# A change to a kernel

A Trainium2 kernel in Tile. Each change is traced through the code before it is run; then its result is given, and at the end why.

## The inputs

From the reference program:

~~~python
D_MODEL = 2048
BATCH = 1
SEQ = 256
DEPTH = 1
GRID_W = 64
CTX_LEN = 256
EPS = 1e-6
ATT_HEADS = 16
ATT_KV_HEADS = 4
ATT_GROUP = ATT_HEADS // ATT_KV_HEADS
ATT_HEAD_DIM = 128
ATT_WIDTH = ATT_HEADS * ATT_HEAD_DIM
ATT_KV_WIDTH = ATT_KV_HEADS * ATT_HEAD_DIM
WINDOW = 128
Q_BLOCK = 128
ROPE_BASE = 10000.0
HG_HEADS = 16
HG_EXPAND = 128
HG_HEAD_V = 128
HG_FDIM = HG_HEADS * HG_EXPAND
HG_VDIM = HG_HEADS * HG_HEAD_V
CHUNK = 64
LB_REST_INIT = 1.5
N_BRANCH = 2
OFF_ATT_Q = 0
OFF_ATT_K = OFF_ATT_Q + ATT_WIDTH
OFF_ATT_V = OFF_ATT_K + ATT_KV_WIDTH
OFF_ATT_G = OFF_ATT_V + ATT_KV_WIDTH
OFF_HG_Q = OFF_ATT_G + ATT_WIDTH
OFF_HG_FF = OFF_HG_Q + HG_FDIM
OFF_HG_FB = OFF_HG_FF + HG_FDIM
OFF_HG_I = OFF_HG_FB + HG_FDIM
OFF_HG_G = OFF_HG_I + HG_VDIM
OFF_MERGE = OFF_HG_G + HG_VDIM
IN_COLS = OFF_MERGE + N_BRANCH * D_MODEL
kernel_name = 'hybrid_hgrn2_swa_sink_block'
_drawn_inputs = setup_inputs
def setup_inputs(seed: int = 0) -> dict:
    key = jax.random.key(seed)
    ks = jax.random.split(key, 17)
    f32 = jnp.float32
    nrm = lambda k, shape: jax.random.normal(k, shape, dtype=f32)
    return {
        'x': nrm(ks[0], (BATCH, SEQ, D_MODEL)),
        'c': nrm(ks[1], (BATCH, D_MODEL)),
        'ctx': nrm(ks[2], (BATCH, CTX_LEN, D_MODEL)),
        'c_ctx': nrm(ks[3], (D_MODEL,)),
        'w_ada': nrm(ks[4], (DEPTH, D_MODEL, 3 * D_MODEL)) * (0.5 * D_MODEL ** -0.5),
        'b_ada': nrm(ks[5], (DEPTH, 3 * D_MODEL)) * 0.02,
        'norm_gain': 1.0 + 0.02 * nrm(ks[6], (DEPTH, D_MODEL)),
        'w_in': nrm(ks[7], (DEPTH, D_MODEL, IN_COLS)) * D_MODEL ** -0.5,
        'b_merge': nrm(ks[8], (DEPTH, N_BRANCH, D_MODEL)) * 0.02,
        'lb_logits_fwd': (0.1 * nrm(ks[9], (DEPTH + 1, HG_FDIM))).at[-1].add(LB_REST_INIT),
        'lb_logits_bwd': (0.1 * nrm(ks[10], (DEPTH + 1, HG_FDIM))).at[-1].add(LB_REST_INIT),
        'hgrn_norm_gain': 1.0 + 0.02 * nrm(ks[11], (DEPTH, HG_VDIM)),
        'w_o_hgrn': nrm(ks[12], (DEPTH, HG_VDIM, D_MODEL)) * HG_VDIM ** -0.5,
        'sink_logits': nrm(ks[13], (DEPTH, ATT_HEADS)) * 0.5,
        'w_o_attn': nrm(ks[14], (DEPTH, ATT_WIDTH, D_MODEL)) * ATT_WIDTH ** -0.5,
        'w_out': nrm(ks[15], (DEPTH, D_MODEL, D_MODEL)) * D_MODEL ** -0.5,
        'final_norm_gain': 1.0 + 0.02 * nrm(ks[16], (D_MODEL,)),
    }
def setup_inputs(seed=0):
    import zlib
    import numpy as np
    out = dict(_drawn_inputs(seed))
    spreads = {}
    factors = {'ctx': 6.502,
     'c_ctx': 3.121,
     'b_ada': 5.965,
     'norm_gain': 8.0,
     'b_merge': 21.596,
     'lb_logits_fwd': 2.936,
     'lb_logits_bwd': 2.984,
     'hgrn_norm_gain': 39.943,
     'sink_logits': 8.0,
     'final_norm_gain': 8.418}
    for name, (base, spread) in spreads.items():
        noise = np.random.default_rng([zlib.crc32(name.encode()), seed]).standard_normal(out[name].shape)
        drawn = base * np.exp(spread * noise) if base else spread * noise
        out[name] = jnp.asarray(drawn.astype(out[name].dtype))
    for name, factor in factors.items():
        out[name] = (out[name] * factor).astype(out[name].dtype)
    return out
~~~

## The kernel

This version passes the check below. Parts that the changes do not touch are left out, as marked.

~~~python
from contextlib import ExitStack
import concourse.bass as bass
import concourse.tile as tile
from concourse import mybir
from concourse._compat import with_exitstack
F32 = mybir.dt.float32
F32R = mybir.dt.float32r
U8 = mybir.dt.uint8
AF = mybir.ActivationFunctionType
ALU = mybir.AluOpType
PSUM = bass.MemoryType.PSUM
P = 128
D = 2048
T = 256
KT = D // P
HD = 128
EPS = 1e-6
NEG = -3.0e38
PRIO = 100000
C_Q, C_K, C_V, C_G = 0, 2048, 2560, 3072
C_HQ, C_FF, C_FB, C_HI, C_HG = 5120, 7168, 9216, 11264, 13312
C_MA, C_MB = 15360, 17408
K_ID = 0
K_COS = 128
K_SIN = K_COS + 2 * HD
K_TRI = K_SIN + 2 * HD
K_END = K_TRI + 2 * P
LEVELS = (1, 2, 4, 8, 16)
@with_exitstack
def block_kernel(ctx: ExitStack, tc: tile.TileContext, x, c, cx, c_ctx, w_ada, b_ada, norm_gain, w_in,
# ... lines 31 to 33 left out
    def pl(name, bufs=1, **kw):
        return tc.tile_pool(name=name, bufs=bufs, **kw)
    few = ctx.enter_context(pl("few", side="right"))
    fp = ctx.enter_context(pl("fp", side="right"))
    pad = ctx.enter_context(pl("pad"))
    base = ctx.enter_context(pl("base"))
    wp = ctx.enter_context(pl("wp"))
    pj = ctx.enter_context(pl("pj", 4, space=PSUM))
    ps = ctx.enter_context(pl("ps", 1, space=PSUM))
    dram = ctx.enter_context(pl("dram", space=bass.MemoryType.DRAM))
    def row_bcast(src, n):
        return bass.AP(src.tensor, src.offset, [[0, P], [1, n]])
    def wload(w, row0, nk, col0, ncol, rp=None):
        raw = (rp or wp).tile([P, 1024], F32, tag="raw", name="raw", bufs=8 if rp else 5)
        rv = raw[:, : len(col0) * nk * ncol].rearrange("p (g k c) -> p g k c", g=len(col0), k=nk)
        for g, co in enumerate(col0):
            nc.sync.dma_start(rv[:, g], w[row0: row0 + nk * P, co: co + ncol].rearrange("(k p) c -> p k c", p=P))
        return raw, rv
    last_lo = [None]
    def wchunk(w, row0, nk, col0, ncol):
        cl = col0 if isinstance(col0, tuple) else (col0,)
        raw, rv = wload(w, row0, nk, cl, ncol)
        h = wp.tile([P, 1024], F32R, tag="wh", name="wh", bufs=3)
        lo = wp.tile([P, 1024], F32R, tag="wl", name="wl", bufs=3)
        n = len(cl) * nk * ncol
        with tc.high_priority(PRIO):
            act.activation(h[:, :n], raw[:, :n], AF.Copy)
            last_lo[0] = dve.tensor_tensor(lo[:, :n], raw[:, :n], h[:, :n].bitcast(F32), op=ALU.subtract).ins
        parts = [(h[:, g * nk * ncol: (g + 1) * nk * ncol].rearrange("p (k c) -> p k c", k=nk),
                  lo[:, g * nk * ncol: (g + 1) * nk * ncol].rearrange("p (k c) -> p k c", k=nk)) for g in range(len(cl))]
        return parts if isinstance(col0, tuple) else parts[0]
    def mm3(o, s, m, first, last):
        pe.matmul(o, s[0], m[0], start=first, stop=False)
        pe.matmul(o, s[0], m[1], start=False, stop=False)
        pe.matmul(o, s[1], m[0], start=False, stop=last)
    def mm_high_first(parts):
        for o, s, m, first, _ in parts:
            pe.matmul(o, s[0], m[0], start=first, stop=False)
            pe.matmul(o, s[1], m[0], start=False, stop=False)
        for o, s, m, _, last in parts:
            pe.matmul(o, s[0], m[1], start=False, stop=last)
    def bank(name="pj"):
        return pj.tile([P, 512], F32, tag="pj", name=name)
    def proj_tok_g(w, col0, src, toks):
        banks = [bank() for _ in toks]
        for k0 in range(0, KT, 2):
            h, lo = wchunk(w, k0 * P, 2, col0, 512)
            mm_high_first([(banks[i], src(k0 + j, t), (h[:, j, :], lo[:, j, :]), k0 + j == 0, k0 + j == KT - 1)
                           for j in range(2) for i, t in enumerate(toks)])
            yield len(toks) * 6 * 512
        return banks
    def result(g):
        while True:
            try:
                next(g)
            except StopIteration as e:
                return e.value
    def proj_tok(*a):
        return result(proj_tok_g(*a))
    def proj_col_chunk(banks, ch, k0, ntok, nk=4, j0=0):
        h, lo = ch
        for i in range(2):
            cs = slice(i * P, (i + 1) * P)
            for j in range(j0, j0 + nk):
                kt = k0 + j
                mm3(banks[i][:, :ntok], (h[:, j, cs], lo[:, j, cs]), (xH[:, kt, :ntok], xL[:, kt, :ntok]),
                    kt == 0, kt == KT - 1)
    def proj_col_g(w, col0):
        banks = [bank() for _ in range(2)]
        for k0 in range(0, KT, 4):
            proj_col_chunk(banks, wchunk(w, k0 * P, 4, col0, 256), k0, 512)
            yield 24 * 512
        return banks
    def proj_col_x_g(w, col0):
        banks = [bank() for _ in range(2)]
        for k0 in range(0, KT, 4):
            h, lo = wchunk(w, k0 * P, 4, col0, 256)
            parts = [(banks[i], slice(i * P, (i + 1) * P), j) for j in range(4) for i in range(2)]
            for o, cs_, j in parts:
                pe.matmul(o.rearrange("p (a t) -> p a t", a=2), h[:, j, cs_], xHL[:, :, k0 + j, :T],
                          start=k0 + j == 0, stop=False)
            for o, cs_, j in parts:
                pe.matmul(o[:, :T], lo[:, j, cs_], xH[:, k0 + j, :T], start=False, stop=k0 + j == KT - 1)
            yield 24 * T
        return banks
    def halves_sum(bank_, tag, bufs):
        o = base.tile([P, 512], F32, tag=tag, name="hsum", bufs=bufs)
        act.activation(o[:, :T], bank_[:, T:], AF.Copy)
        dve.tensor_tensor(o[:, :T], bank_[:, :T], o[:, :T], op=ALU.add)
        return o[:, :T]
    cs = few.tile([P, K_END], F32, name="cs")
    ident = cs[:, K_ID: K_ID + P]
    mk = pad.tile([P, len(LEVELS), 32], U8, name="mk")
    crow = pad.tile([48, P], F32, name="crow")
    pad.tile([P, 88], F32, name="space0")
    mhalf = pad.tile([P, 8], F32, name="mhalf")
    pool.memset(mhalf, -0.5)
    xHL = base.tile([P, 2, KT, 512], F32R, tag="xHL", name="xHL")
    xH, xL = xHL[:, 0], xHL[:, 1]
    cols = pad.tile([P, P], F32, name="cols")
    lbc = pad.tile([P, 4, 16], F32, name="lbc")
    turn = [0]
    def alt():
        turn[0] ^= 1
        return f"al{turn[0] + 1}"
    def rstd_of(ss, n, rs):
        w = ss.shape[1]
        pool.tensor_scalar(rs, ss, 1.0 / n, EPS, op0=ALU.mult, op1=ALU.add)
        pool.tensor_tensor(rs, rs, mhalf[:, :w], op=ALU.pow)
    def x_st(kt, t):
        sl = slice(t * P, (t + 1) * P)
        return xH[:, kt, sl], xL[:, kt, sl]
    def gate_chunk(acc, g, k0):
        cc = cg[:, k0: k0 + 1]
        if k0 == 0:
            dve.tensor_scalar(acc, wg, cc, None, op0=ALU.mult)
        else:
            dve.scalar_tensor_tensor(acc, wg, cc, acc, op0=ALU.mult, op1=ALU.add)
    def gate_end(acc, g):
        tq = ps.tile([P, 512], F32, tag="o" if g == 2 else "tp", name="tqg")
        for q in range(4):
            pe.transpose(tq[:, q * P: (q + 1) * P], acc[:, q * P: (q + 1) * P], ident)
        red = pad.tile([P, 4], F32, tag="redg", name="redg")
        dve.tensor_reduce(red, tq.rearrange("p (q k) -> p q k", q=4), mybir.AxisListType.X, ALU.add)
        gv = gcol[:, 4 * g: 4 * g + 4]
        dve.tensor_tensor(gv, red, gv, op=ALU.add)
    def forget(banks, d, h0, F):
        for i in range(2):
            sg = base.tile([P, 512], F32, tag="sm", name="sg", bufs=3)
            act.activation(sg, banks[i], AF.Sigmoid)
            dve.tensor_scalar(F[:, i, :], sg, lbc[:, 2 + d, h0 + i: h0 + i + 1],
                              lbc[:, d, h0 + i: h0 + i + 1], op0=ALU.mult, op1=ALU.add)
    cg = pad.tile([P, KT], F32, name="cg")
    gcol = few.tile([P, KT], F32, name="gcol")
    few.tile([P, 16], F32, name="space1")
    gate_rows = dram.tile([KT, P], F32, name="gate_rows")
    F_dr = [[dram.tile([P, 1024], F32, name=f"F{d}_{n}") for n in range(8)] for d in range(2)]
    v_dr = [[dram.tile([P, 1024], F32, name=f"v{g}_{t}") for t in range(2)] for g in range(4)]
    hg_dr = [dram.tile([P, 1024], F32, name=f"hg{g}") for g in range(4)]
    ma_dr = [dram.tile([P, 1024], F32, name=f"ma{n}") for n in range(4)]
    mb_dr = [dram.tile([P, 1024], F32, name=f"mb{n}") for n in range(4)]
    kv_dr = [[dram.tile([P, 1024], F32, name=f"kv{i}_{t}") for t in range(2)] for i in range(2)]
    qr_dr = [dram.tile([P, 1024], F32, name=f"qr{j}") for j in range(4)]
    q_dr = [[dram.tile([P, 1024], F32, name=f"q{j}_{z}") for z in range(2)] for j in range(4)]
    ag_dr = [dram.tile([P, 1024], F32, name=f"ag{j}") for j in range(4)]
    FIRST = (("F0", 2), ("F1", 1), ("F0", 2))
    with pl("st", reuse_waits="tile") as st:
        acc0 = fp.tile([P, 2, 512], F32, tag="acc", name="acc0")
        cT = acc0[:, 1, :].rearrange("p (k r) -> p k r", r=32)
        mod = st.tile([P, 2, KT, 2], F32, name="mod")
        rows = st.tile([48, P], F32, name="rows")
        rows2 = st.tile([80, P], F32, name="rows2")
        csig = st.tile([32, P], F32, name="csig")
        ssx = st.tile([P, 4], F32, name="ssx")
        ssy = st.tile([P, 4, 4], F32, name="ssy")
        rsx = st.tile([P, 4], F32, name="rsx")
        st.tile([P, 32], F32, name="space")
        X = st.tile([P, 4, D], F32, name="X")
        rv = lambda a: a.rearrange("(r p) -> r p", p=P)
        with tc.high_priority(3 * PRIO):
# ... lines 194 to 201 left out
            tp = ps.tile([P, 512], F32, tag="tp", name="tp")
# ... lines 203 to 209 left out
        tp = ps.tile([P, 512], F32, tag="tp", name="tp")
# ... lines 211 to 213 left out
        dgx = base.tile([P, 512], F32, tag="bb", name="dgx", bufs=2)
        ones = base.tile([P, 512], F32, tag="bb", name="onesx", bufs=2)[:, :P]
        pool.memset(ones, 1.0)
        rsb = acc0[:, 0, :]
        def turn_x(i):
            for n in range(4):
                junk = base.tile([P, 512], F32, tag="sm", name="junk", bufs=3)
# ... lines 221 to 239 left out
        def spread_rs():
            pr_ = ps.tile([P, 512], F32, tag="al2", name="prs")
            pe.matmul(pr_, ones, dgx, start=True, stop=True)
            with tc.high_priority(2 * PRIO):
                act.activation(rsb, pr_, AF.Copy)
        def modulation(k, n):
            w = n * P
            pa = ps.tile([P, 512], F32, tag="al1", name="pa")
            for k0 in range(0, KT, 4):
                rv_ = st.tile([P, 2, 4, 256], F32, tag="raw", name="raw", bufs=4)[:, :, :, :w]
# ... lines 250 to 256 left out
            part = base.tile([P, 512], F32, tag="bb", name="part", bufs=2)
# ... lines 258 to 263 left out
            tq = ps.tile([P, 512], F32, tag="tp", name="tq")
            for q in range(2 * n):
                pe.transpose(tq[:, q * P: (q + 1) * P], part[:, q * P: (q + 1) * P], ident)
            red = st.tile([P, 4, 2], F32, tag="red", name="red", bufs=2)
# ... lines 268 to 275 left out
        def halves(t):
            return [t[:, i * T: (i + 1) * T].rearrange("p (a t) -> p a t", a=2) for i in range(2)]
        rsh = halves(rsb)
        def modulate(kt, between=None, behind=None):
            xm = base.tile([P, 512], F32, tag="sm", name="xm", bufs=3)
# ... lines 281 to 296 left out
        def bounds():
            tb = ps.tile([P, 512], F32, tag="tp", name="tp")
# ... lines 299 to 301 left out
            lm = st.tile([P, 2, 16], F32, name="lm")
            le = st.tile([P, 2, 2, 16], F32, name="le")
# ... lines 304 to 311 left out
        def first_loads(u, k, n):
            raws[u] = [wload(w_in, k * P, n, (co,), nc_)[0][:, : n * nc_] for co, nc_ in ((C_FF, 512), (C_FB, 256))]
        def first_highs(u, n):
            tg, nb = FIRST[u % 3]
            f = [wp.tile([P, 1024], F32R, tag=tg_, name=tg_, bufs=3)[:, : n * 512] for tg_ in ("wh", "wl")]
            qt = fp.tile([P, 2, 512], F32R, tag=tg, name="wq", bufs=nb)
            q = [qt[:, r, : n * 256] for r in range(2)]
            for hl, raw in zip((f, q), raws[u]):
                act.activation(hl[0], raw, AF.Copy)
            fv = [a.rearrange("p (k c) -> p k c", k=n) for a in f]
            chunks[u] = [[a[:, :, :256] for a in fv], [a.rearrange("p (k c) -> p k c", k=n) for a in q],
                         [a[:, :, 256:] for a in fv]]
            return [lambda hl=hl, raw=raw: dve.tensor_tensor(hl[1], raw, hl[0].bitcast(F32), op=ALU.subtract)
                    for hl, raw in zip((f, q), raws[u])]
# ... lines 326 to 334 left out
                def with_low(b):
                    for o, hw, lw in parts[b]:
                        pe.matmul(o, hw, xL[:, kt, :], start=False, stop=last)
# ... lines 338 to 353 left out
        def take(g, n):
            for _ in range(n):
                next(g, None)
        def rest(n):
            idle = ps.tile([P, 512], F32, tag="tp", name="idle")
            for q in range(n):
                pe.transpose(idle[:, (q % 4) * P: (q % 4 + 1) * P], ident, ident)
        UNITS = [(k, 2) for k in range(0, KT, 2)]
# ... lines 362 to 368 left out
        with tc.manual_schedule(engines={mybir.EngineType.PE, mybir.EngineType.SP, mybir.EngineType.Activation,
# ... lines 370 to 381 left out
            first = [(bank(), bank()), (bank(), bank()),
                     tuple(ps.tile([P, 512], F32, tag=tg, name="pf") for tg in ("o", "al2"))]
            plan = {0: 2, 2: 3, 3: 9}
            for u, (k, n) in enumerate(UNITS):
# ... lines 386 to 394 left out
                for i, _ in enumerate(first_pieces(first, u, k, n)):
                    take(after, plan.get(i, 0))
                    if i == 3 and u + 1 < len(UNITS):
                        first_loads(u + 1, *UNITS[u + 1])
        with tc.manual_schedule(engines={mybir.EngineType.PE, mybir.EngineType.SP}):
            for b, (d, h0) in enumerate(((0, 0), (1, 0), (0, 2))):
                tg, nb = FIRST[b]
                ff = fp.tile([P, 2, 512], F32, tag=tg, name="ff", bufs=nb)
# ... lines 403 to 406 left out
        mkf = wp.tile([P, 1024], F32, tag="raw", name="mkf", bufs=5)[:, : 32 * len(LEVELS)]
# ... lines 408 to 410 left out
    def bank8():
        i = turn8[0] % 8
        turn8[0] += 1
        return bank() if i < 4 else ps.tile([P, 512], F32, tag=("tp", "o", "al1", "al2")[i - 4], name="pm")
    def half(a, h):
        return a.rearrange("p (a h t) -> p a h t", a=2, h=2)[:, :, h, :]
    def pairs_of(a):
        return a.rearrange("p (a t) -> p a t", a=2)
    def run(g):
        for _ in g:
            pass
    def output_gate(g):
        bg = yield from proj_tok_g(w_in, C_HG + 512 * g, x_st, range(2))
        for t in range(2):
            sg = base.tile([P, 512], F32, tag="sm", name="sgg", bufs=3)
            act.activation(sg, bg[t], AF.Sigmoid)
            dve.tensor_tensor(sg, bg[t], sg, op=ALU.mult)
            nc.gpsimd.dma_start(hg_dr[g][:, t * 512: (t + 1) * 512], sg)
    def gates():
        def fetch(g, k0):
            nc.gpsimd.dma_start(wg, w_ada[k0 * P: (k0 + 1) * P, 4096 + 512 * g: 4608 + 512 * g])
        fetch(0, 0)
        yield
        for g in range(4):
            for k0 in range(KT):
                gate_chunk(accT[:, 0, :], g, k0)
                if (g, k0) != (3, KT - 1):
                    fetch(g + (k0 + 1) // KT, (k0 + 1) % KT)
                yield
            gate_end(accT[:, 0, :], g)
        yield
        tg = ps.tile([P, 512], F32, tag="tp", name="tgr")
        pe.transpose(tg[:KT, :P], gcol, ident)
        grow_ = base.tile([P, 512], F32, tag="sm", name="grow", bufs=3)
        act.activation(grow_[:KT, :P], tg[:KT, :P], AF.Copy)
        nc.gpsimd.dma_start(gate_rows, grow_[:KT, :P])
    with pl("sp", reuse_waits="tile") as sp:
        S = sp.tile([P, 2, 4, 8, T], F32R, name="S")
        t_at = [0]
        def tmp():
            t_at[0] ^= 1
            return sp.tile([P, 1024], F32, tag="T", name="T") if t_at[0] else \
                fp.tile([P, 1024], F32, tag="acc", name="T")
        def token_sums(g):
            def a(h, kh):
                return [X[:, 8 * kh + 4 * g: 8 * kh + 4 * g + 4, :].rearrange("p k (a h t) -> p k a h t", a=2, h=2)
                        [:, :, :, h, :].bitcast(F32) for X in (xH, xL)]
            def v(t):
                return t.rearrange("p (k a t) -> p k a t", k=4, a=2)
            def put(i, t):
                ks = slice(4 * g, 4 * g + 4)
                dst = [S[:, z, i, ks, :].rearrange("p k t -> p (k t)") for z in range(2)]
                act.activation(dst[0], t, AF.Copy)
                dve.tensor_tensor(dst[1], t, dst[0].bitcast(F32), op=ALU.subtract)
            def step(out, x_, y_, op):
                dve.tensor_tensor(out, x_, y_, op=op)
# ... lines 467 to 479 left out
        def sums(i):
            return lambda k: S[:, :, i, k, :].rearrange("p z (a t) -> p z a t", a=2)
        def sides(h, kh):
            return lambda k: xHL[:, :, 8 * kh + k, :].rearrange("p z (a h t) -> p z a h t", a=2, h=2)[:, :, :, h, :]
        ORDER = ((0, "b11", sides(0, 0)), (1, "t1", sums(0)), (2, "t2", sums(1)), (3, "b22", sums(3)),
                 (4, "t3", sums(2)), (5, "b21", sides(0, 1)), (6, "t4", sides(1, 1)))
        def combos(b):
            def sub(o, x_, y_):
                with tc.high_priority(PRIO):
                    dve.tensor_tensor(o, x_, y_, op=ALU.subtract)
# ... lines 490 to 501 left out
        def two(src):
            h = wp.tile([P, 1024], F32R, tag="wh", name="wh", bufs=3)
            lo = wp.tile([P, 1024], F32R, tag="wl", name="wl", bufs=3)
            with tc.high_priority(PRIO):
                act.activation(h, src, AF.Copy)
                dve.tensor_tensor(lo, src, h.bitcast(F32), op=ALU.subtract)
            return h, lo
        def quad_col(d, h0):
# ... lines 510 to 514 left out
            sg = [base.tile([P, 512], F32, tag="sm", name="sg", bufs=3) for _ in range(2)]
            s15 = fp.tile([P, 2, 512], F32, tag="F1", name="s15")
            su = None
            def joined(m, s, dst):
                dve.tensor_tensor(s, m, s, op=ALU.add)
                dve.tensor_tensor(dst, pairs_of(s[:, :T]), pairs_of(s[:, T:]), op=ALU.add)
            for (i, _, mv), src in zip(ORDER, combos(b)):
# ... lines 522 to 529 left out
                with tc.high_priority(2 * PRIO):
                    if i < 2:
                        act.activation(s15[:, i, :], m_[i], AF.Copy)
                    elif i == 2:
                        su = base.tile([P, 512], F32, tag="bb", name="su", bufs=2)
# ... lines 535 to 544 left out
            F = fp.tile([P, 2, 512], F32, tag="F0", name="F0", bufs=2)
# ... lines 546 to 550 left out
        def quad_tok(col0, dst):
            m_ = [None] * 7
            out = [fp.tile([P, 2, 512], F32, tag="F0", name="vo", bufs=2) for _ in range(2)]
            sn = {}
            def add(o, x_, y_):
                dve.tensor_tensor(o, x_, y_, op=ALU.add)
            def done_with(i):
                def place(t, c):
                    return out[t][:, :, c * T: (c + 1) * T]
                with tc.high_priority(2 * PRIO):
                    if i < 2:
                        sn[i] = base.tile([P, 512], F32, tag="sm", name="sn", bufs=3)
                        act.activation(sn[i], m_[i], AF.Copy)
                    elif i == 2:
                        sn[2] = base.tile([P, 512], F32, tag="bb", name="sn", bufs=2)
                        add(sn[2], m_[2], sn[0])
                    elif i == 3:
                        sn[3] = base.tile([P, 512], F32, tag="bb", name="sn", bufs=2)
                        add(sn[3], sn[2], sn[1])
                        add(place(0, 1), pairs_of(m_[3]), pairs_of(sn[3]))
                    elif i == 4:
                        add(sn[2], m_[4], sn[2])
                        add(place(1, 1), pairs_of(sn[2]), pairs_of(sn[1]))
                    elif i == 5:
                        add(place(0, 0), pairs_of(m_[5]), pairs_of(sn[0]))
                    else:
                        add(place(1, 0), pairs_of(m_[6]), pairs_of(sn[2]))
            for s in range(2):
                b = {n: wload(w_in, 1024 * (n[0] == "2") + 512 * s, 4, (col0 + T * (n[1] == "2"),), T)[0]
                     for n in ("11", "12", "22", "21")}
                for (i, _, st_), src in zip(ORDER, combos(b)):
                    h, lo = [a.rearrange("p (k c) -> p k c", k=4) for a in two(src)]
                    if s == 0:
                        m_[i] = bank8()
                    st4 = [(k, z) for k in range(4) for z in range(2)]
                    for k, z in st4:
                        o = m_[i][:, z * T: (z + 1) * T]
                        sh, sl = [st_(4 * s + k)[:, a, z, :] for a in range(2)]
                        pe.matmul(o, sh, h[:, k, :], start=s == 0 and k == 0 and z == 0, stop=False,
                                  skip_group_check=True)
                        pe.matmul(o, sl, h[:, k, :], start=False, stop=False, skip_group_check=True)
                    for k, z in st4:
                        o = m_[i][:, z * T: (z + 1) * T]
                        pe.matmul(o, st_(4 * s + k)[:, 0, z, :], lo[:, k, :], start=False,
                                  stop=s == 1 and k == 3 and z == 1, skip_group_check=True)
                    if s == 1:
                        done_with(i)
            for t in range(2):
                nc.gpsimd.dma_start(dst[t], out[t].rearrange("p a c -> p (a c)"))
        with tc.manual_schedule(engines={mybir.EngineType.PE}):
            bv0 = proj_tok(w_in, C_HI, x_st, range(4))
            for g in range(2):
                token_sums(g)
            for t in range(2):
                vo = fp.tile([P, 2, 512], F32, tag="F0", name="vo", bufs=2)
                with tc.high_priority(2 * PRIO):
                    act.activation(vo[:, 0, :], bv0[t], AF.Copy)
                    dve.tensor_copy(vo[:, 1, :], bv0[2 + t])
                nc.gpsimd.dma_start(v_dr[0][t], vo.rearrange("p a c -> p (a c)"))
            run(output_gate(0))
            for g in range(1, 4):
# ... lines 612 to 618 left out
    def bias_row(row, n, late=None):
        bb = base.tile([P, 512], F32, tag="bb", name="bb", bufs=2)
        if late is not None:
            pool.tensor_copy(bb[:, 0:1], late)
        nc.gpsimd.dma_start(bb, row_bcast(b_merge[row: row + 1, n * 512: (n + 1) * 512], 512))
        return bb
    hp = ctx.enter_context(pl("hg", reuse_waits="tile"))
    bH = hp.tile([P, KT, T], F32R, name="bH")
    bL = hp.tile([P, KT, T], F32R, name="bL")
    zero = few.tile([P, 1], F32, name="zero")
    pool.memset(zero, 0.0)
    zeros = zero.to_broadcast([P, T])
    def ctx_decay(F, ds):
        rev = lambda a: bass.AP(a.tensor, a.offset + T - 2, [list(a.ap[0]), [-1, T - 1]])
        for d in ds:
            e = base.tile([P, 512], F32, tag="sm", name="e", bufs=3).rearrange("p (h t) -> p h t", h=2)
            for i in range(2):
                if d == 0:
                    pool.memset(e[:, i, T - 1: T], 1.0)
                    dve.tensor_tensor_scan(rev(e[:, i, 0: T - 1]), rev(F[0][:, i, T + 1: 512]), zeros[:, : T - 1], 1.0,
                                           ALU.mult, ALU.add)
                else:
                    pool.memset(e[:, i, 0:1], 1.0)
                    dve.tensor_tensor_scan(e[:, i, 1:T], F[1][:, i, T: 511], zeros[:, : T - 1], 1.0, ALU.mult, ALU.add)
            dve.scalar_tensor_tensor(F[d][:, :, T:], F[d][:, :, T:], -1.0, e, op0=ALU.add, op1=ALU.mult)
    def pair(g, p, F, banks_q):
        h0 = 4 * g + 2 * p
        v, vc = vv[:, 0], vv[:, 1]
        A = hp.tile([P, 4, 512], F32, tag="A", name="A")
        X2 = hp.tile([P, 2048], F32, tag="X2", name="X2")
        E = [F[d][:, :, T:] for d in range(2)]
        qk = hp.tile([P, 2, 512], F32, tag="qk", name="qk")
        qT, ksum = qk[:, 0, :], qk[:, 1, :]
        Kmt = hp.tile([P, 2, 512], F32, tag="Km", name="Kmt")
        def v3(ap):
            return ap.rearrange("p (h t) -> p h t", h=2)
# ... lines 655 to 666 left out
        def mix(a0, da, t0, nt, b):
            return bass.AP(Af.tensor, Af.offset + a0 * 512 + t0,
                           [pst, [2 * b, nt // (2 * b)], [da * 512 + b, 2], [1, b]])
# ... lines 670 to 672 left out
        def copies(b):
            for slots, a in ((kslot, 0), (qslot, 1)):
                if b in slots:
                    dst, src = slots[b], mix(a, 3 - 2 * a, 0, 512, b)
                    if len(dst.shape) == 3:
                        for h in range(2):
                            act.activation(dst[:, h].rearrange("p (n two b) -> p n two b", two=2, b=b),
                                           mix(a, 3 - 2 * a, h * T, T, b), AF.Copy)
                    else:
                        act.activation(dst.rearrange("p (n two b) -> p n two b", two=2, b=b), src, AF.Copy)
        def cut(slot, t0, n):
            return slot[:, t0 // T, t0 % T: t0 % T + n] if len(slot.shape) == 3 else slot[:, t0: t0 + n]
        def level(al, c0, b):
            n = 64 if b == 64 else 32
            for a in range(4):
                for g in range(4):
# ... lines 689 to 699 left out
                    pe.matmul(o, ky, mv, start=True, stop=True, tile_position=(0, 32 * g))
        def keep(al, c0, b):
            if b == 64:
                for c in range(2):
# ... lines 704 to 713 left out
        def spread():
            for g in range(4):
                rows = slice(32 * g, 32 * g + 32)
                for z in range(2):
                    c0 = 32 * (g ^ z)
                    act.activation(AT[rows, 0:4, c0: c0 + 32], near[rows, :, 32 * z: 32 * z + 32], AF.Copy)
# ... lines 720 to 742 left out
        AT = X2[:, :512].rearrange("p (a t) -> p a t", a=4)
        near = X2[:, 512:768].rearrange("p (a b) -> p a b", a=4)
        TT = X2[:, 1024:]
        def al_bank():
            return ps.tile([P, 512], F32, tag=alt(), name="al")
        wT = X2[:, 1024:].rearrange("p (a s) -> p a s", a=8)
        for d in range(2):
            tw = ps.tile([P, 512], F32, tag=alt(), name="tw")
# ... lines 751 to 760 left out
        so = hp.tile([P, 2, 512], F32, tag="so", name="so")
        qslot[64] = so[:, 1]
        S = so[:, 0, :].rearrange("p (d h v) -> p d h v", d=2, h=2)
        sb = ps.tile([P, 512], F32, tag="o", name="sb")
# ... lines 765 to 787 left out
        for al, c0, b in ((a3, 0, 8), (a3, P, 16), (a3, 2 * P, 32), (a4, 0, 64)):
            level(al, c0, b)
        kt = ps.tile([P, 512], F32, tag="o", name="kt")
# ... lines 791 to 794 left out
        KT = Kmt[:, 0, :]
        act.activation(KT, kt, AF.Copy)
        for al, c0, b in ((a3, 0, 8), (a3, P, 16), (a3, 2 * P, 32), (a4, 0, 64)):
# ... lines 798 to 813 left out
        ob = ps.tile([P, 2, 2, HD], F32, tag="o", name="ob")
# ... lines 815 to 823 left out
        srs = few.tile([P, 8], F32, tag="ss", name="ss", bufs=2)
# ... lines 825 to 835 left out
        def turned():
            to = ps.tile([P, 2, 2, HD], F32, tag="tp", name="to")
            for i in range(2):
                for t in range(2):
                    pe.transpose(to[:, i, t, :], ot[:, t, i, :], ident)
            for i in range(2):
                h = h0 + i
                gc = cols[:, 112 + h: 113 + h]
                tv = to[:, i].rearrange("p t v -> p (t v)")
                act.activation(bH[:, h, :], tv, AF.Copy, scale=gc)
                dve.scalar_tensor_tensor(bL[:, h, :], tv, gc, bH[:, h, :].bitcast(F32), op0=ALU.mult, op1=ALU.subtract)
        done[:] = [turned]
    done = []
    STEP = 24 * 512
# ... lines 850 to 864 left out
    def load_values(g, p):
        cl = slice(p * T, (p + 1) * T)
        for z in (1, 0):
            for t in range(2):
                nc.gpsimd.dma_start(vv[:, z, t, :], v_dr[g][t].rearrange("p (a c) -> p a c", a=2)[:, z, cl])
        nc.gpsimd.dma_start(hg, hg_dr[g].rearrange("p (t c) -> p t c", t=2)[:, :, cl])
    def merge_out(row, n):
        bb = bias_row(row, n)
        bm = yield from proj_tok_g(w_in, (C_MA, C_MB)[row] + n * 512, x_st, range(2))
        for t in range(2):
            sg = base.tile([P, 512], F32, tag="sm", name="sgm", bufs=3)
            dve.tensor_tensor(sg, bm[t], bb, op=ALU.add)
            act.activation(sg, sg, AF.Sigmoid)
            nc.scalar.dma_start((ma_dr, mb_dr)[row][n][:, t * 512: (t + 1) * 512], sg)
    def rope(dst, src, t):
        cos = cs[:, K_COS + t * HD: K_COS + (t + 1) * HD].unsqueeze(1).unsqueeze(1).to_broadcast([P, 2, 2, HD])
        dve.tensor_tensor(dst, src.rearrange("p (r h d) -> p r h d", r=2, h=2), cos, op=ALU.mult)
        tmp = base.tile([P, 4, 2, 2, 32], F32, tag="bb", name="rt", bufs=2)
        sv = src.rearrange("p (h a s d) -> p h a s d", h=4, a=2, s=2)
        sn = cs[:, K_SIN + t * HD: K_SIN + (t + 1) * HD].rearrange("p (a s d) -> p a s d", a=2, s=2)
        for s in range(2):
            dve.tensor_tensor(tmp[:, :, :, s, :], sv[:, :, :, 1 - s, :],
                              sn[:, :, s, :].unsqueeze(1).to_broadcast([P, 4, 2, 32]), op=ALU.mult)
        tf = tmp.rearrange("p (r h) a s d -> p r h (a s d)", r=2)
        dve.tensor_tensor(dst, dst, tf, op=ALU.add)
    XH, XL = xH[:, :, T:], xL[:, :, T:]
    def split(dh, dl, src, **kw):
        act.activation(dh, src, AF.Copy, **kw)
        dve.tensor_tensor(dl, src, dh.bitcast(F32), op=ALU.subtract)
    tasks, task = [], [None]
    def tasks_on():
        if task[0]:
            task[0]()
        task[0] = tasks.pop(0)() if tasks else None
    def turn_tile(src, dst, scale=1.0):
        tk = ps.tile([P, 512], F32, tag="tp", name="tkt")
        for j in range(4):
            pe.transpose(tk[:, j * P: (j + 1) * P], src[:, j * HD: (j + 1) * HD], ident)
        tk = tk.rearrange("p (r c) -> p r c", r=dst[0].shape[1])
        act.activation(dst[0], tk, AF.Copy, scale=scale)
        dve.scalar_tensor_tensor(dst[1], tk, scale, dst[0].bitcast(F32), op0=ALU.mult, op1=ALU.subtract)
    def attn_keys(z, t):
        def fetch():
            kr = base.tile([P, 512], F32, tag="sm", name="kr", bufs=3)
            nc.gpsimd.dma_start(kr, kv_dr[0][t][:, z * 512: (z + 1) * 512])
            if z == 0:
                kx, kr = kr, base.tile([P, 512], F32, tag="sm", name="kx", bufs=3)
                rope(kr.rearrange("p (r h d) -> p r h d", r=2, h=2), kx, t)
            return lambda: turn_tile(kr, [X[:, z: 8: 2, t * P: (t + 1) * P] for X in (XH, XL)])
        return fetch
    def attn_values():
        for t in range(4):
            vr = base.tile([P, 512], F32, tag="sm", name="vr", bufs=3)
            nc.gpsimd.dma_start(vr, kv_dr[1][t % 2][:, (t // 2) * 512: (t // 2 + 1) * 512])
            rows = slice(8 + 2 * t, 10 + 2 * t)
            split(XH[:, rows, :], XL[:, rows, :], vr.rearrange("p (r c) -> p r c", r=2))
            yield
    def attn_queries(j):
        def fetch(t):
            qr = base.tile([P, 512], F32, tag="sm", name="qr", bufs=3)
            nc.gpsimd.dma_start(qr, qr_dr[j][:, t * 512: (t + 1) * 512])
            def then():
                q = [XL[:, 8 + 4 * z + 2 * t: 10 + 4 * z + 2 * t, :] for z in range(2)]
                turn_tile(qr, q, HD ** -0.5)
                for z in range(2):
                    nc.gpsimd.dma_start(q_dr[j][z][:, t * 512: (t + 1) * 512].rearrange("p (r c) -> p r c", r=2),
                                        q[z].bitcast(F32))
            return then
        bq = yield from proj_tok_g(w_in, C_Q + 512 * j, x_st, range(2))
        for t in range(2):
            qr = base.tile([P, 512], F32, tag="sm", name="qr", bufs=3)
            rope(qr.rearrange("p (r h d) -> p r h d", r=2, h=2), bq[t], t)
            nc.gpsimd.dma_start(qr_dr[j][:, t * 512: (t + 1) * 512], qr)
            tasks.append(lambda t=t: fetch(t))
    def attn_gates(j):
        for hf in range(2):
            bg = yield from proj_col_x_g(w_in, C_G + 512 * j + 256 * hf)
            for i, b in enumerate(bg):
                gs = halves_sum(b, "bb", 2)
                sg = base.tile([P, 512], F32, tag="sm", name="sga", bufs=3)[:, :T]
                act.activation(sg, gs, AF.Sigmoid)
                dve.tensor_tensor(sg, sg, gs, op=ALU.mult)
                c0 = (2 * hf + i) * T
                nc.gpsimd.dma_start(ag_dr[j][:, c0: c0 + T], sg)
    def load_forgets(n):
        F = [None, None]
        for d in range(2):
            F[d] = fp.tile([P, 2, 512], F32, tag=f"F{d}", name=f"F{d}", bufs=2 - d)
            nc.gpsimd.dma_start(F[d].rearrange("p i t -> p (i t)"), F_dr[d][n])
            yield
        for d in range(2):
            ctx_decay(F, (d,))
            yield
        return F
    def side_work():
        values = attn_values()
        tasks.extend(attn_keys(z, t) for z in range(2) for t in range(2))
        blocks = (output_gate(1), merge_out(0, 0), output_gate(2), attn_queries(0), merge_out(0, 1), output_gate(3),
                  attn_queries(1), merge_out(0, 2), attn_gates(0), merge_out(0, 3), attn_queries(2), merge_out(1, 0),
                  attn_gates(1), merge_out(1, 1), attn_queries(3), merge_out(1, 2), attn_gates(2), merge_out(1, 3),
                  attn_gates(3))
        for n, g in enumerate(blocks):
            for k, got in enumerate(g):
                yield got
                if n > 16 and k % 2:
                    next(values, None)
            yield 0
    side = side_work()
    SIDE = (20, 20, 20, 20, 20, 20, 20, 31)
    def inputs(n, res):
        units, F, at = 0, None, [2.5, 5, 6.5, 8]
        steps = load_forgets(n + 1) if n < 7 else iter(())
        for i in range(SIDE[n]):
            if i in (7, 10, 13, 16):
                tasks_on()
            got = next(side, None)
            if got is None:
                break
            units += got
            if at and units >= at[0] * STEP:
                at.pop(0)
                next(steps, None)
            yield got
        if n < 7:
            F = result(steps)
            res[:] = [F, (yield from proj_col_x_g(w_in, C_HQ + 2 * (n + 1) * HD))]
        else:
            run(side)
    def with_gates(filler):
        for got in filler:
            count[0] += got
            if count[0] >= 1.25 * STEP:
                count[0] -= 1.25 * STEP
                with tc.issue_after(last_lo[0]):
                    next(gate, None)
            yield got
    y = [None] * 4
    with tc.manual_schedule(engines={mybir.EngineType.PE}):
        accT = fp.tile([P, 2, 512], F32, tag="acc", name="acc")
        gate, count = gates(), [0]
        vv = hp.tile([P, 2, 2, T], F32, tag="v", name="v")
        hgw = hp.tile([P, 2, 512], F32, tag="gate", name="hgw")
# ... lines 1007 to 1017 left out
    def b_st(kt, t):
        sl = slice(t * P, (t + 1) * P)
        return bH[:, kt, sl], bL[:, kt, sl]
    merged = []
    def part_a(n):
        by = yield from proj_tok_g(w_oh, n * 512, b_st, range(2))
        merged.extend((n, t, by[t]) for t in range(2))
    run(gate)
    def k_mov(j):
        return XH[:, 2 * j: 2 * j + 2, :], XL[:, 2 * j: 2 * j + 2, :]
    def v_st(kt, j):
        r, co = 8 + 2 * kt + j // 2, (j % 2) * HD
        return XH[:, r, co: co + HD], XL[:, r, co: co + HD]
    sgb = {}
    Q_TAGS = (("v", "qk"), ("gate", "so"))
    G_TAGS = ((hp, "Km"), (fp, "acc"))
    def gt_tile(j, shape, name):
        po, tg = G_TAGS[j % 2]
        return po.tile(shape, F32, tag=tg, name=name)
    at = hp
    with tc.manual_schedule(engines={mybir.EngineType.PE}):
        sk = few.tile([P, 16], F32, name="sk")
        pool.tensor_copy(sk[:, 0:1], gcol[:, 0:1])
        nc.gpsimd.dma_start(sk, row_bcast(sink, 16))
        def load_queries(j, st):
            st["q"] = [at.tile([P, 2, 4, P], F32R, tag=tg, name="qTa") for tg in Q_TAGS[j % 2]]
            for z in range(2):
                nc.gpsimd.dma_start(st["q"][z].rearrange("p a h t -> p (a h t)"), q_dr[j][z])
        def load_gates(j, st):
            st["g"] = gt_tile(j, [P, 4, T], "ga")
            nc.gpsimd.dma_start(st["g"].rearrange("p h t -> p (h t)"), ag_dr[j])
        def attend(sts):
            prs, pTs = {}, {}
            def scores(n):
                j, t, i = n // 8, n // 4 % 2, n % 4
                h = 4 * j + i
                sc = ps.tile([P, 512], F32, tag=alt(), name="sc")
# ... lines 1055 to 1057 left out
                mx = few.tile([P, 4], F32, tag="mx", name="mx", bufs=4)
# ... lines 1059 to 1062 left out
                pr = base.tile([P, 512], F32, tag=tg, name="pr", bufs=nb)
# ... lines 1064 to 1069 left out
            def turned(n):
                i = n % 4
                if i == 0:
                    pTs[n // 4] = [at.tile([P, 4, 4, P], F32R, tag=tg, name="pT") for tg in ("A", "X2")]
                pT = pTs[n // 4]
                tk = ps.tile([P, 4, P], F32, tag="tp", name="tkp")
                for q in range(4):
                    pe.transpose(tk[:, q, :], prs[n][:, q * P: (q + 1) * P], ident)
                split(pT[0][:, :, i, :], pT[1][:, :, i, :], tk)
            def values(m):
                j, t = m // 2, m % 2
                pT = pTs[m]
                ob = ps.tile([P, 512], F32, tag="o", name="oba")
                for kt in range(4):
                    mm3(ob, v_st(kt, j), [X[:, kt].rearrange("p h t -> p (h t)") for X in pT], kt == 0, kt == 3)
                br = base.tile([P, 4, P], F32, tag="bb", name="br", bufs=2)
                dve.tensor_tensor(br, ob.rearrange("p (h t) -> p h t", h=4), sts[j]["g"][:, :, t * P: (t + 1) * P],
                                  op=ALU.mult)
                hs = slice(4 * j, 4 * j + 4)
                split(xH[:, hs, t * P: (t + 1) * P], xL[:, hs, t * P: (t + 1) * P], br)
# ... lines 1090 to 1106 left out
        def fill():
            for n in range(4):
                for k, _ in enumerate(part_a(n)):
                    yield
                    if merged and k in (1, 3):
                        merge()
            while merged:
                merge()
                yield
        def merge():
            n, t, b = merged.pop(0)
            with tc.issue_after(last_lo[0]):
                dve.tensor_tensor(y[n][:, t, :], b, y[n][:, t, :], op=ALU.mult)
# ... lines 1120 to 1123 left out
        def load_y(n):
            y[n] = hp.tile([P, 2, 512], F32, tag="qk", name="y") if n == 3 else \
                fp.tile([P, 2, 512], F32, tag="F0" if n < 2 else "F1", name="y", bufs=2 if n < 2 else 1)
            nc.gpsimd.dma_start(y[n].rearrange("p t c -> p (t c)"), ma_dr[n])
# ... lines 1128 to 1134 left out
    xv = [at.tile([P, D], F32, tag=tg, name="xv") for tg in ("A", "X2")]
    fg = [at.tile([P, 1024], F32, tag="v", name="fg"), None]
    gt = [at.tile([P, 1024], F32, tag=tg, name="gt") for tg in Q_TAGS[1]]
# ... lines 1138 to 1142 left out
    def part_b(n):
        by = proj_tok(w_oa, n * 512, x_st, range(2))
        for t in range(2):
            yt = base.tile([P, 512], F32, tag="sm", name="yt", bufs=3)
            dve.tensor_tensor(yt, by[t], sgb[n][:, t, :], op=ALU.mult)
            dve.tensor_tensor(y[n][:, t, :], y[n][:, t, :], yt, op=ALU.add)
        tks = [ps.tile([P, 4, P], F32, tag=tg, name="tky") for tg in ("tp", "o")]
# ... lines 1150 to 1156 left out
    def load_merge(n):
        sgb[n] = gt_tile(n, [P, 2, 512], "sgb")
        nc.gpsimd.dma_start(sgb[n].rearrange("p t c -> p (t c)"), mb_dr[n])
# ... lines 1160 to 1164 left out
    def y_st(kt, t):
        sl = slice(t * P, (t + 1) * P)
        return XH[:, kt, sl], XL[:, kt, sl]
    fin = few.tile([P, 16], F32, name="fin")
    ssf = fin[:, :10].rearrange("p (t n) -> p t n", t=2)
    rsf = fin[:, 10:12]
    def settle(t, bo, c0, width, slot):
        cl = slice(c0, c0 + width)
        ch = slice(c0 % 1024, c0 % 1024 + width)
        ht = base.tile([P, 512], F32, tag="bb", name="ht", bufs=2)[:, :width]
        dve.tensor_tensor(ht, bo, gt[c0 // 1024][:, ch], op=ALU.mult)
        dve.tensor_tensor(xv[t][:, cl], xv[t][:, cl], ht, op=ALU.add)
        sq = base.tile([P, 512], F32, tag="sm", name="fsq", bufs=3)[:, :width]
        act.activation(sq, xv[t][:, cl], AF.Square, accum_out=ssf[:, t, slot: slot + 1])
        dve.tensor_tensor(xv[t][:, cl], xv[t][:, cl], fg[c0 // 1024][:, ch], op=ALU.mult)
    lw = [fp.tile([P, 4, 256], F32, tag=tg, name="lw", bufs=nb) for tg, nb in FIRST] + \
        [fp.tile([P, 4, 256], F32, tag="acc", name="lw")]
    fg[1] = at.tile([P, 1024], F32, tag="qk", name="fg")
# ... lines 1183 to 1186 left out
    def last_weights(i):
        ks = slice(4 * i, 4 * i + 4)
        dve.tensor_tensor(lw[i], lw[i], gt[1][:, 768:].unsqueeze(1).to_broadcast([P, 4, 256]), op=ALU.mult)
        split(bH[:, ks, :], bL[:, ks, :], lw[i])
# ... lines 1191 to 1211 left out
    for t in range(2):
# ... lines 1213 to 1216 left out
        with tc.high_priority(PRIO):
# ... lines 1218 to 1220 left out
            sq = base.tile([P, 512], F32, tag="sm", name="fsq", bufs=3)[:, :256]
# ... lines 1222 to 1224 left out
        for c0, c1, on_act in ((0, 512, True), (512, 1024, False), (1024, 1536, True), (1536, D, False)):
# ... lines 1226 to 1255 left out
def kernel(**inputs):
# ... lines 1257 to 1261 left out
    ins = {
        "x": a["x"][0], "c": a["c"], "ctx": a["ctx"][0], "c_ctx": a["c_ctx"], "w_ada": a["w_ada"][0],
        "b_ada": a["b_ada"][0], "norm_gain": a["norm_gain"][0], "w_in": a["w_in"][0], "b_merge": a["b_merge"][0],
        "lb_logits_fwd": a["lb_logits_fwd"], "lb_logits_bwd": a["lb_logits_bwd"],
        "hgrn_norm_gain": a["hgrn_norm_gain"][0], "w_o_hgrn": a["w_o_hgrn"][0], "sink_logits": a["sink_logits"],
        "w_o_attn": a["w_o_attn"][0], "w_out": a["w_out"][0], "final_norm_gain": a["final_norm_gain"],
# ... lines 1268 to 1271 left out
    for name, v in ins.items():
        v = np.ascontiguousarray(v)
        arrays[f"in_{name}_dram"] = v
        args.append(nc.dram_tensor(f"in_{name}_dram", v.shape, mybir.dt.from_np(v.dtype), kind="ExternalInput").ap())
    args.append(nc.dram_tensor("out_0_dram", (T, D), F32, kind="ExternalOutput").ap())
# ... lines 1277 to 1281 left out
~~~

## The check

Each version is built for the chip and then run in the instruction-level simulator with its race detector on. The run must end, and the outputs must be finite and agree with the reference within bounds. A version can fail by a data race, a semaphore race, a deadlock, NaN or inf, wrong values, a read of memory that it has not written, or a refusal by the build. The simulator fills memory that was never written with NaN and refuses most reads of bytes that still belong to an earlier tile. Tile gives a tile its slot at its first write; tiles of one tag take their slots in the order in which the code first writes them, while other ready work may be reordered; a deadlock over slots is found when the kernel is built.

## Change 1, to the kernel above

~~~diff
--- before.py
+++ after.py
@@ -49,7 +49,12 @@
         for g, co in enumerate(col0):
             nc.sync.dma_start(rv[:, g], w[row0: row0 + nk * P, co: co + ncol].rearrange("(k p) c -> p k c", p=P))
         return raw, rv
-    last_lo = [None]
+    last_hi, last_lo = [None], [None]
+    def behind_chunk():
+        both = ExitStack()
+        both.enter_context(tc.issue_after(last_hi[0]))
+        both.enter_context(tc.issue_after(last_lo[0]))
+        return both
     def wchunk(w, row0, nk, col0, ncol):
         cl = col0 if isinstance(col0, tuple) else (col0,)
         raw, rv = wload(w, row0, nk, cl, ncol)
@@ -57,7 +62,7 @@
         lo = wp.tile([P, 1024], F32R, tag="wl", name="wl", bufs=3)
         n = len(cl) * nk * ncol
         with tc.high_priority(PRIO):
-            act.activation(h[:, :n], raw[:, :n], AF.Copy)
+            last_hi[0] = act.activation(h[:, :n], raw[:, :n], AF.Copy).ins
             last_lo[0] = dve.tensor_tensor(lo[:, :n], raw[:, :n], h[:, :n].bitcast(F32), op=ALU.subtract).ins
         parts = [(h[:, g * nk * ncol: (g + 1) * nk * ncol].rearrange("p (k c) -> p k c", k=nk),
                   lo[:, g * nk * ncol: (g + 1) * nk * ncol].rearrange("p (k c) -> p k c", k=nk)) for g in range(len(cl))]
@@ -419,13 +424,19 @@
     def run(g):
         for _ in g:
             pass
+    outs, tasks, task = [], [], [None]
+    def send():
+        while outs:
+            o = outs.pop(0)
+            nc.scalar.dma_start(*o[:2])
+            tasks.extend(o[2:])
     def output_gate(g):
         bg = yield from proj_tok_g(w_in, C_HG + 512 * g, x_st, range(2))
         for t in range(2):
             sg = base.tile([P, 512], F32, tag="sm", name="sgg", bufs=3)
             act.activation(sg, bg[t], AF.Sigmoid)
             dve.tensor_tensor(sg, bg[t], sg, op=ALU.mult)
-            nc.gpsimd.dma_start(hg_dr[g][:, t * 512: (t + 1) * 512], sg)
+            outs.append((hg_dr[g][:, t * 512: (t + 1) * 512], sg))
     def gates():
         def fetch(g, k0):
             nc.gpsimd.dma_start(wg, w_ada[k0 * P: (k0 + 1) * P, 4096 + 512 * g: 4608 + 512 * g])
@@ -608,6 +619,7 @@
                     dve.tensor_copy(vo[:, 1, :], bv0[2 + t])
                 nc.gpsimd.dma_start(v_dr[0][t], vo.rearrange("p a c -> p (a c)"))
             run(output_gate(0))
+            send()
             for g in range(1, 4):
                 quad_tok(C_HI + 512 * g, v_dr[g])
             for i, co in enumerate((C_K, C_V)):
@@ -891,11 +903,8 @@
     def split(dh, dl, src, **kw):
         act.activation(dh, src, AF.Copy, **kw)
         dve.tensor_tensor(dl, src, dh.bitcast(F32), op=ALU.subtract)
-    tasks, task = [], [None]
     def tasks_on():
-        if task[0]:
-            task[0]()
-        task[0] = tasks.pop(0)() if tasks else None
+        task[0] = (task[0]() if task[0] else None) or (tasks.pop(0)() if tasks else None)
     def turn_tile(src, dst, scale=1.0):
         tk = ps.tile([P, 512], F32, tag="tp", name="tkt")
         for j in range(4):
@@ -907,17 +916,24 @@
         def fetch():
             kr = base.tile([P, 512], F32, tag="sm", name="kr", bufs=3)
             nc.gpsimd.dma_start(kr, kv_dr[0][t][:, z * 512: (z + 1) * 512])
-            if z == 0:
-                kx, kr = kr, base.tile([P, 512], F32, tag="sm", name="kx", bufs=3)
-                rope(kr.rearrange("p (r h d) -> p r h d", r=2, h=2), kx, t)
-            return lambda: turn_tile(kr, [X[:, z: 8: 2, t * P: (t + 1) * P] for X in (XH, XL)])
+            dst = [X[:, z: 8: 2, t * P: (t + 1) * P] for X in (XH, XL)]
+            if z:
+                return lambda: turn_tile(kr, dst)
+            def rotate():
+                kx = base.tile([P, 512], F32, tag="sm", name="kx", bufs=3)
+                with behind_chunk():
+                    rope(kx.rearrange("p (r h d) -> p r h d", r=2, h=2), kr, t)
+                return lambda: turn_tile(kx, dst)
+            return rotate
         return fetch
     def attn_values():
         for t in range(4):
             vr = base.tile([P, 512], F32, tag="sm", name="vr", bufs=3)
             nc.gpsimd.dma_start(vr, kv_dr[1][t % 2][:, (t // 2) * 512: (t // 2 + 1) * 512])
+            yield
             rows = slice(8 + 2 * t, 10 + 2 * t)
-            split(XH[:, rows, :], XL[:, rows, :], vr.rearrange("p (r c) -> p r c", r=2))
+            with behind_chunk():
+                split(XH[:, rows, :], XL[:, rows, :], vr.rearrange("p (r c) -> p r c", r=2))
             yield
     def attn_queries(j):
         def fetch(t):
@@ -934,18 +950,23 @@
         for t in range(2):
             qr = base.tile([P, 512], F32, tag="sm", name="qr", bufs=3)
             rope(qr.rearrange("p (r h d) -> p r h d", r=2, h=2), bq[t], t)
-            nc.gpsimd.dma_start(qr_dr[j][:, t * 512: (t + 1) * 512], qr)
-            tasks.append(lambda t=t: fetch(t))
+            outs.append((qr_dr[j][:, t * 512: (t + 1) * 512], qr, lambda t=t: fetch(t)))
     def attn_gates(j):
         for hf in range(2):
-            bg = yield from proj_col_x_g(w_in, C_G + 512 * j + 256 * hf)
+            cols_ = proj_col_x_g(w_in, C_G + 512 * j + 256 * hf)
+            for k in range(4):
+                yield next(cols_)
+                if k == 0 and outs:
+                    with behind_chunk():
+                        send()
+            bg = result(cols_)
             for i, b in enumerate(bg):
                 gs = halves_sum(b, "bb", 2)
                 sg = base.tile([P, 512], F32, tag="sm", name="sga", bufs=3)[:, :T]
                 act.activation(sg, gs, AF.Sigmoid)
                 dve.tensor_tensor(sg, sg, gs, op=ALU.mult)
                 c0 = (2 * hf + i) * T
-                nc.gpsimd.dma_start(ag_dr[j][:, c0: c0 + T], sg)
+                outs.append((ag_dr[j][:, c0: c0 + T], sg))
     def load_forgets(n):
         F = [None, None]
         for d in range(2):
@@ -953,11 +974,12 @@
             nc.gpsimd.dma_start(F[d].rearrange("p i t -> p (i t)"), F_dr[d][n])
             yield
         for d in range(2):
-            ctx_decay(F, (d,))
+            with behind_chunk() if last_lo[0] else ExitStack():
+                ctx_decay(F, (d,))
             yield
         return F
     def side_work():
-        values = attn_values()
+        values, NB = attn_values(), 19
         tasks.extend(attn_keys(z, t) for z in range(2) for t in range(2))
         blocks = (output_gate(1), merge_out(0, 0), output_gate(2), attn_queries(0), merge_out(0, 1), output_gate(3),
                   attn_queries(1), merge_out(0, 2), attn_gates(0), merge_out(0, 3), attn_queries(2), merge_out(1, 0),
@@ -966,7 +988,10 @@
         for n, g in enumerate(blocks):
             for k, got in enumerate(g):
                 yield got
-                if n > 16 and k % 2:
+                if outs and k == 0:
+                    with behind_chunk():
+                        send()
+                if n > NB - 3:
                     next(values, None)
             yield 0
     side = side_work()
~~~

### Trace

**Step 1. Hunks in order.**
- `last_hi` and `behind_chunk()` are new. `behind_chunk()` joins two `tc.issue_after` blocks, and `wchunk` now stores the ACT copy in `last_hi[0]`.
- `outs`, `tasks`, `task` and `send()` are new. `send()` empties `outs` through `nc.scalar.dma_start`.
- `output_gate` queues two `"sm"` tiles (bufs=3) for `hg_dr[g]` instead of storing them.
- After `run(output_gate(0))` there is a `send()`.
- `tasks_on` lets a task return a follow-up task.
- `attn_keys` for z=0 splits into fetch, rotate and turn. Tiles kr and kx are `"sm"`.
- `attn_values` yields between load and split.
- `attn_queries` queues qr with its task, and `attn_gates` queues sg for `ag_dr[j]`, with a `send()` after its first piece of each half.
- `load_forgets` puts `ctx_decay` behind the chunk.
- `side_work` sends after piece k=0 of each block, and advances `values` for n > 16 on every k.

**Step 2. `issue_after` with unset instructions?** `send()` after `output_gate(0)` uses no `behind_chunk`. `ctx_decay` tests `last_lo[0]`. Every other use follows a `wchunk` in the same generator, which sets both entries. The line `last_hi[0] = act.activation(...).ins` precedes the low part, so both are set together. Closed.

**Step 3. Engines and memory of the moved stores.** `nc.scalar.dma_start(*o[:2])` is F32 to F32, SBUF to DRAM, with no cast and no accumulate. The Trainium skill's DMA page ties only cast and accumulate to GpSimd, so a plain store from ACT is legal. `merge_out` issues the same kind of store. Data order between store and later load comes from Tile's tracked dependencies on the DRAM tiles, in traced order. For qr, the task enters `tasks` only after its store is traced, through `tasks.extend(o[2:])`, so no fetch is traced ahead of its store.

**Step 4. Can `"sm"` deadlock?** A `proj_tok_g` block has 8 pieces, and `yield 0` makes 9. Stage 0:
- Before i=7, `tasks_on` fetches kr (slot 1).
- i=8 writes sg0 and sg1 of `output_gate(1)` (slots 2 and 3).
- i=9 is `merge_out` piece k=0.
- Before i=10, rotate wants kx. kr is still an operand, so kx needs the slot of sg0 or sg1.
- The stores of those are traced just after, at the resume in i=10.

The question is whether a store waits on kx. The store sits on ACT behind `last_hi` of the chunk at i=9, which needs its raw load and a `wh` slot freed by earlier matmuls. Neither needs kx, whose turn is traced only at i=13. The store is ready work and may run before rope's first write. No cycle shows here; `weave`, which interleaves the pair work, is left out.

Middle trip: `attn_queries(0)` is block 3 and ends at piece 35, stage 1, i=15, with two qr tiles held. Key calls are:
- stage 0: fetch, rotate, turn+fetch, rotate;
- stage 1: turn+fetch, turn+fetch, turn, and nothing at i=16.

No fourth tile is needed there before the store.

**Step 5. Do all tasks finish?** `attn_queries(3)` is block 14 and ends at piece 134. Its `send()` happens on the call at piece 136, that is stage 6, i=16, after that call's `tasks_on`. Stage 7 then has:
- i=7: fetch t=0;
- i=10: turn t=0 and fetch t=1;
- i=13: turn t=1.

All done. `then()` returns None, so `or` falls to the pop. Closed by that expression.

**Step 6. `attn_values` against query staging.** Four loads with two yields each make 8 yields. n=17 and n=18 supply 8 calls each, 16 in all, so all four splits run. Block 17 begins at piece 153, stage 7, i=13. The last staging turn is traced before it, and the first split comes two calls later. The order traced is staging, `q_dr` store, values. Tile orders the overwrite behind the store's read. Closed.

**Step 7. Does every entry of `outs` leave?** Producers and the flush that follows each:
- `output_gate(0)`: the explicit `send()`.
- `output_gate(1..3)`, blocks 0, 2 and 5: k=0 of blocks 1, 3 and 6.
- `attn_queries(0..3)`, blocks 3, 6, 10 and 14: k=0 of blocks 4, 7, 11 and 15.
- `attn_gates(0)`, block 8: half hf=0 appends columns 0 and 256. At hf=1, `if k == 0 and outs` sends them. Half hf=1 appends columns 512 and 768, and k=0 of block 9 sends them.
- `attn_gates(1)` and `(2)`, blocks 12 and 16: the same, with blocks 13 and 17.
- `attn_gates(3)`, block 18: hf=0 goes out at hf=1. Half hf=1 appends `c0 = 512` and `c0 = 768`. The generator ends, `side_work` executes `yield 0`, and the loop over 19 blocks ends.

There is no block 19 to supply a k=0.

**Step 8. Could another line flush these two?** SIDE sums to 7·20 + 31 = 171 = 19·9, so the last counted call is that final `yield 0`. For n=7, `run(side)` resumes after it, finds no block and stops. `inputs` has no `send()`. The name `send` is created by this change and its three call sites are all in the diff: after `output_gate(0)`, in `attn_gates`, and in `side_work`. Left-out lines are unchanged and so cannot call it. The replaced line `nc.gpsimd.dma_start(ag_dr[j][:, c0: c0 + T], sg)` was the only writer of these bytes. So `ag_dr[3][:, 512:1024]` is never written, on any schedule.

**Step 9. Is that half read?** `load_gates(j, st)` copies `ag_dr[j]` whole into `st["g"]`, [P, 4, 256]. Heads i=2 and 3 of group 3 occupy exactly columns 512 to 1023. `values(m)` with m=6 and 7 has j=3 and multiplies `ob` by `sts[j]["g"]`. The loop of `attend` is partly left out, but 16 heads in groups of four need j=3, and `hs = slice(12, 16)` supplies rows that `x_st` reads in `part_b`. The DMA reads 512 columns per partition never written, filled with NaN by the simulator. If that read were let through, NaN would reach `br`, then xH and the output.

**Step 10. Forecast.** The `"sm"` tightness is a possible risk with no cycle found. The lost final flush is certain on every schedule: the last two gate tiles of group 3 stay in `outs`. The first fault expected is the load of the unwritten half of `ag_dr[3]`, with NaN as its consequence.

Verdict before the run: it reads memory that it has not written, or goes out of bounds (chance of passing: 4 in 100).

### Result

The version produced NaN or inf.

~~~text
NonfiniteError: ag3_146 has 65536 nan elements, 50%
~~~

## Trying a fix

Steps 7 to 9 found this fault: `ag3_146` is `ag_dr[3]`, and 65536 elements, 50%, are 128 partitions times the 512 unwritten columns. A repair must send the last two entries of `outs` after block 18 appends them, within a call that is counted.

~~~diff
--- before.py
+++ after.py
@@ -994,4 +994,6 @@
                 if n > NB - 3:
                     next(values, None)
+            if n == NB - 1:
+                send()
             yield 0
     side = side_work()
~~~

The added `send()` runs when block 18 is exhausted, before the last of the 171 pieces, so both stores into `ag_dr[3][:, 512:1024]` are traced before `load_gates` reads them. The two "sm" tiles wait for no later tile, and all value splits end in block 17. No slot count grows. The remaining risk is a race or a wrong value that the NaN hid; a pass is expected. Chance of passing: 90 in 100.

The patched version passed the check.

The run confirms that a flush after block 18 gives every queued gate tile its store before `load_gates`; no chip ran the patched version. The patch cures the fault and keeps the queue, the ACT stores and `behind_chunk()`. It gives up nothing but a deferral that no later block could have ended. The demand above for "a call that is counted" is too strict: `run(side)` would finish the generator too, and any `send()` traced after block 18 appends the tiles, before `load_gates` and before later `"sm"` tiles need their slots, would store them.

## Why change 1 failed

Every queued store must be issued before its bytes are read. That rule comes from the code; the NaN fill is the check's. Before the change `attn_gates` stored each tile as soon as it was computed, so the end of the generator could strand nothing.

A chip would be harmed (not run): by the code, `values` would multiply heads 14 and 15 by whatever that DRAM held.

The trace in hindsight. The forecast had the fault right; its verdict named the read of unwritten memory, while the check reported the NaN. Steps 7 and 8 decided it, and they hold.

Step 1 is false where it calls `tasks` and `task` new: the diff only moves them up from beside `tasks_on`, and nothing rests on it.

Step 2 is false in "Every other use follows a `wchunk` in the same generator": `rotate` is called by `tasks_on` and the splits run in `attn_values`, neither of which calls `wchunk`. Earlier calls such as `proj_tok(w_in, C_HI, x_st, range(4))` have already set both entries, so its conclusion holds.

Step 4 left the `"sm"` slots open, with `weave` left out. The patched version keeps those lines, and it was built and run without a slot deadlock. Step 9 partly rested on the left-out lines of `attend`; the message agrees about the unwritten half.

To carry over. When a change turns immediate stores into a queue that the next block of a generator flushes, follow the last producer to the generator's end and check that a flush is still reached before its bytes are read.
